# A change to a kernel

A Trainium2 kernel in Tile. Each change is traced through the code before it is run; then its result is given, and at the end why.

## The inputs

From the reference program:

~~~python
D_MODEL = 1024
BATCH = 1
SEQ = 2048
DEPTH = 2
HEAD_DIM = 64
Q_HEADS = 8
KV_HEADS = 2
GROUP = Q_HEADS // KV_HEADS
ATTN_WIDTH = Q_HEADS * HEAD_DIM
KV_WIDTH = KV_HEADS * HEAD_DIM
WINDOW = 128
BLOCK = 128
POOL_WIDTH = D_MODEL - ATTN_WIDTH
POOL_WINDOWS = (2, 4, 8, 16)
POOL_GROUPS = len(POOL_WINDOWS)
POOL_GC = POOL_WIDTH // POOL_GROUPS
EVEN_IN = ATTN_WIDTH + 2 * KV_WIDTH + ATTN_WIDTH + POOL_WIDTH + POOL_WIDTH
EVEN_MIX = ATTN_WIDTH + POOL_WIDTH
CONV_WIDTH = D_MODEL
CONV_K = 31
ODD_IN = 3 * CONV_WIDTH
EPS = 1e-6
NEG = -1e30
N_EVEN = (DEPTH + 1) // 2
N_ODD = DEPTH // 2
kernel_name = "hybrid_swa_pool_conformer_sandwich"
_drawn_inputs = setup_inputs
def setup_inputs(seed: int = 0) -> dict:
    key = jax.random.key(seed)
    ks = jax.random.split(key, 16)
    f32 = jnp.float32
    nrm = lambda k, shape, s: jax.random.normal(k, shape, f32) * s
    return {
        'x': nrm(ks[0], (BATCH, SEQ, D_MODEL), 1.0),
        'pre_norm': 1.0 + nrm(ks[1], (DEPTH, D_MODEL), 0.05),
        'post_norm': 1.0 + nrm(ks[2], (DEPTH, D_MODEL), 0.05),
        'a_w_in': nrm(ks[3], (N_EVEN, D_MODEL, EVEN_IN), D_MODEL ** -0.5),
        'a_sinks': nrm(ks[4], (N_EVEN, Q_HEADS), 0.5),
        'b_pool_w': nrm(ks[5], (N_EVEN, POOL_GROUPS, POOL_GC, POOL_GC), POOL_GC ** -0.5),
        'b_pool_scale': 1.0 + nrm(ks[6], (N_EVEN, POOL_WIDTH), 0.1),
        'ab_w_out': nrm(ks[7], (N_EVEN, EVEN_MIX, D_MODEL), EVEN_MIX ** -0.5),
        'c_w_in': nrm(ks[8], (N_ODD, D_MODEL, ODD_IN), D_MODEL ** -0.5),
        'c_dw_w': nrm(ks[9], (N_ODD, CONV_K, 1, CONV_WIDTH), CONV_K ** -0.5),
        'c_dw_b': nrm(ks[10], (N_ODD, CONV_WIDTH), 0.02),
        'c_ln_g': 1.0 + nrm(ks[11], (N_ODD, CONV_WIDTH), 0.05),
        'c_ln_b': nrm(ks[12], (N_ODD, CONV_WIDTH), 0.02),
        'c_w_out': nrm(ks[13], (N_ODD, CONV_WIDTH, D_MODEL), CONV_WIDTH ** -0.5),
    }
def setup_inputs(seed=0):
    import zlib
    import numpy as np
    out = dict(_drawn_inputs(seed))
    spreads = {}
    factors = {'a_sinks': 4.598, 'c_ln_b': 4.863}
    for name, (base, spread) in spreads.items():
        noise = np.random.default_rng([zlib.crc32(name.encode()), seed]).standard_normal(out[name].shape)
        drawn = base * np.exp(spread * noise) if base else spread * noise
        out[name] = __import__('jax').numpy.asarray(drawn.astype(out[name].dtype))
    for name, factor in factors.items():
        out[name] = (out[name] * factor).astype(out[name].dtype)
    return out
~~~

## The kernel

This version passes the check below. Parts that the changes do not touch are left out, as marked.

~~~python
import concourse.bass as bass
import concourse.tile as tile
from concourse import mybir
from concourse.masks import make_identity
F32 = mybir.dt.float32
F32R = mybir.dt.float32r
AF = mybir.ActivationFunctionType
ALU = mybir.AluOpType
PSUM = bass.MemoryType.PSUM
DRAM = bass.MemoryType.DRAM
P = 128
D = 1024
KT = D // P
S = 2048
TH = 1024
NH = S // TH
BL = 512
HB = 256
NB = TH // BL
PH = 8
SG = TH // PH
PB = PH // NB
EPS = 1e-6
CK = 31
HIST = CK - 1
NJ = (CK + PH - 1 + PH - 1) // PH
GPT = P // 16
WIN = (2, 4, 8, 16)
SLOT = 1056
DVE_CONV = (0, 1, 3, 5)
PE_CONV = tuple(i for i in range(KT) if i not in DVE_CONV)
POOL_ORDER = (("u", 3), ("g", 3), ("u", 2), ("g", 2), ("u", 1), ("g", 1), ("u", 0), ("g", 0))
CONV_ORDER = (0, 1, 2, 3, 4, 5, 6, 7)
SLOTS = {
# ... lines 35 to 37 left out
LAG = 1.5
MARGIN = 0.15
class Flow:
    def __init__(self):
        self.t = {"P": 0.0, "V": 0.0, "A": 0.0, "G": 0.0, "S": 0.0}
        self.dma = 0.0
        self.wrote = {}
        self.read = {}
        self.tasks = []
        self.seq = 0
    @staticmethod
    def keys(ap):
        row = list(ap.ap)[0][0]
        lo = ap.offset % row if row else ap.offset
        hi = lo + sum(abs(st) * (n - 1) for st, n in list(ap.ap)[1:])
        return [(ap.name, c) for c in range(lo // 256, hi // 256 + 1)]
# ... lines 54 to 84 left out
    def spawn(self, gen, prio):
        self.seq += 1
        task = [prio, self.seq, gen, 0.0]
        self.tasks.append(task)
        self.tasks.sort(key=lambda q: q[:2])
        return task
    def step(self, task):
        try:
            task[3] = next(task[2])
        except StopIteration:
            self.tasks.remove(task)
# ... lines 96 to 108 left out
    def pump(self):
        while self.once():
            pass
    def wait(self, cond):
        while not cond():
            if self.once():
                continue
            later = [q[3] for q in self.tasks if q[3] is not None and q[3] + MARGIN > self.t["P"]]
            later += [x - LAG for x in (self.t["V"], self.t["A"]) if x - LAG > self.t["P"] + 1e-6]
            if not later:
                raise RuntimeError("nothing can run")
            self.t["P"] = max(self.t["P"], min(later) + MARGIN) + 0.01
class Engine:
    def __init__(self, flow, key, obj):
        self.flow, self.key, self.obj = flow, key, obj
# ... lines 124 to 170 left out
def trunk_kernel(tc, a):
    nc = tc.nc
    flow = Flow()
    V, A, G, T, Q = (Engine(flow, k, e) for k, e in zip("VAGPS", (nc.vector, nc.scalar, nc.gpsimd, nc.tensor, nc.sync)))
    pools = []
    def pool(name, **kw):
        p = tc.tile_pool(name=name, bufs=1, **kw)
        pools.append(p)
        return p.__enter__()
    cp = pool("cp")
    sb = pool("sb")
    ps = pool("ps", space=PSUM)
# ... lines 183 to 187 left out
    shapes = {
        "t2": [P, BL], "wr": [P, KT, P], "wh": [P, KT, P], "wl": [P, KT, P], "xh": [P, BL], "xr": [P, BL], "ab": [P, 2, 2 * P],
        "st": [P, 6, 8], "ms": [P, 4], "rs": [P, 4], "rh": [P, 8],
    }
    def make(tag, cols, dt):
        avail[tag] -= 1
        count[0] += 1
        where = ps if tag in ("mm", "a0", "a1", "pt", "pv") else sb
        shape = [P, SLOT] if tag == "s4" else shapes.get(tag, [P, BL])
        t = where.tile(shape, dt, tag=tag, name=f"{tag}_{count[0]}", bufs=SLOTS[tag])
        owner[t.name] = tag
        if freed[tag]:
            at = freed[tag].pop(0)
            if tag != "s4":
                for c in range(8):
                    flow.read[(t.name, c)] = (at, "-")
        return t[:, :cols] if tag == "s4" else t
    def get(tag, cols=TH, dt=F32):
        while avail[tag] <= 0:
            yield None
        if tag in ("a0", "a1", "pt", "pv") and freed[tag]:
            at = freed[tag][0]
            while avail[tag] <= 0 or at + MARGIN > flow.t["P"]:
                yield at if avail[tag] > 0 else None
                if freed[tag]:
                    at = freed[tag][0]
        return make(tag, cols, dt)
    def grab(tag, cols=TH, dt=F32):
        flow.wait(lambda: avail[tag] > 0)
        return make(tag, cols, dt)
    def put(*tiles):
        for t in tiles:
            tag = owner.pop(t.name)
            at = 0.0
            for c in range(8):
                k = (t.name, c)
                at = max(at, flow.read.get(k, (0, 0))[0], flow.wrote.get(k, (0, 0))[0])
            freed[tag].append(at)
            freed[tag].sort()
            avail[tag] += 1
    def until(cond):
        while not cond():
            yield None
    def spread_tasks(gens, width, prio):
        live = [0]
        def run(g):
            yield from g
            live[0] -= 1
        for g in gens:
            yield from until(lambda: live[0] < width)
            live[0] += 1
            flow.spawn(run(g), prio)
        yield from until(lambda: live[0] == 0)
    def const(shape, name, src=None):
        t = cp.tile(shape, F32, tag=name, name=name)
        if src is not None:
            Q.dma_start(out=t, in_=src)
        return t
    def permuted(t):
        return t.rearrange("f (p s) -> f s p", p=PH)
    def natural(t):
        return t.rearrange("f (s p) -> f s p", p=PH)
    def cols(b):
        return slice(b * BL, (b + 1) * BL)
    x1 = [[dr.tile([KT, P, BL], F32, tag=f"x1_{h}_{b}", name=f"x1_{h}_{b}") for b in range(NB)] for h in range(NH)]
    wseq = []
# ... lines 254 to 262 left out
    def w_load(go):
        for n, (name, i) in enumerate(wseq):
            yield from until(lambda: len(go) >= min(n, NB))
            raw = yield from get("wr")
            wraw.append((name, i, raw, Q.dma_start(out=raw, in_=a[name][i])))
    def w_split():
        for n in range(len(wseq), 0, -1):
# ... lines 270 to 275 left out
            else:
                yield from until(lambda: n > KT or len(last) == KT * NB)
                wh = (yield from get("s4", TH, F32R)).rearrange("p (k f) -> p k f", k=KT)
                wl = (yield from get("s4", TH, F32R)).rearrange("p (k f) -> p k f", k=KT)
            yield A.activation(wh, raw, AF.Copy)
            V.tensor_tensor(out=wl, in0=raw, in1=wh.bitcast(F32), op=ALU.subtract)
            put(raw)
            wready.append((name, i, wh, wl))
    def take(name, i):
        flow.wait(lambda: wready)
        got = wready.pop(0)
        assert got[:2] == (name, i), (got[:2], name, i)
        return got[2:]
    def project(w, src, b, ready=None, part=slice(0, BL), order=tuple(range(KT))):
        wh, wl = w
        bank = grab("mm")
        out = bank[:, :part.stop - part.start]
        for k in order:
            if ready is not None:
                flow.wait(lambda: ready(k, b))
            hi, lo = (t[:, part] for t in src(k, b))
            T.matmul(out, wh[:, k, :], hi, start=k == order[0], stop=False)
            T.matmul(out, wh[:, k, :], lo, start=False, stop=False)
            T.matmul(out, wl[:, k, :], hi, start=False, stop=k == order[-1])
            flow.pump()
        return bank, flow.t["P"]
    def colstats(accs, eps, n=4):
        st = yield from get("pt")
        for c in range(n):
            for acc in accs:
                at = T.matmul(st[:, c:c + 1], acc[:, c * P:(c + 1) * P], ones[:, :1], start=acc is accs[0], stop=acc is accs[-1])
        put(*accs)
        yield at
        return (yield from root(st[:, :n], eps, st))
    def root(total, eps, st):
        n = total.shape[-1]
        ms = yield from get("ms")
        at = V.tensor_scalar(ms[:, :n], total, 1.0 / D, eps, op0=ALU.mult, op1=ALU.add)
        put(st)
        yield at
        rs = yield from get("rs")
        at = G.tensor_tensor(out=rs[:, :n], in0=ms[:, :n], in1=mhalf[:, :n], op=ALU.pow)
        put(ms)
        yield at
        rh = yield from get("rh", dt=F32R)
        at = V.tensor_copy(rh[:, :n], rs[:, :n])
        yield at
        at = V.tensor_tensor(out=rh[:, 4:4 + n], in0=rs[:, :n], in1=rh[:, :n].bitcast(F32), op=ALU.subtract)
        put(rs)
        yield at
        return rh
    def across(rh, n=4):
        bc = yield from get("pv")
        for c in range(n):
            for e in range(2):
                at = T.matmul(bc[:, c * P:(c + 1) * P], rh[:, 4 * e + c:4 * e + c + 1].broadcast_to([P, P]), identr, start=e == 0, stop=e == 1)
        put(rh)
        yield at
        return bc
    def spread(rh, tag="t2"):
        bc = yield from across(rh)
        t = yield from get(tag)
        at = A.activation(t, bc, AF.Copy)
        put(bc)
        yield at
        return t
    def sum_squares(box, src, lat=None):
        if box[0] is None:
            box[0] = yield from get("t2")
            yield A.activation(box[0], src, AF.Square)
        else:
            q = yield from get("t2")
            yield A.activation(q, src, AF.Square)
            V.tensor_tensor(out=box[0], in0=box[0], in1=q, op=ALU.add)
            put(q)
    def split(src, hi, lo, hv, lv, sv):
        yield A.activation(hv, sv, AF.Copy)
        V.tensor_tensor(out=lv, in0=sv, in1=hv.bitcast(F32), op=ALU.subtract)
    def x_stats(half, b):
        parts = yield from get("st")
        for c in range(4):
            for e in range(2):
# ... lines 358 to 363 left out
        at = V.tensor_tensor(out=tot, in0=parts[:, 0, :4], in1=parts[:, 1, :4], op=ALU.add)
# ... lines 365 to 367 left out
    def halves(t):
        return t[:, :BL], t[:, BL:]
    def pairs(tiles):
        return lambda k, b: halves(tiles[b][k])
    def wide(tiles):
        return lambda k, b: tuple(t[:, cols(b)] for t in tiles[k])
    def h_tile(layer, x, f, b, rb, hs, have, own):
        at = V.scalar_tensor_tensor(x, x, pre[:, layer, f:f + 1], rb, op0=ALU.mult, op1=ALU.mult)
        yield at
        t = yield from get("s4", TH, F32R)
        hs[b][f] = t
        hi, lo = halves(t)
        yield A.activation(hi, x, AF.Copy)
        V.tensor_tensor(out=lo, in0=x, in1=hi.bitcast(F32), op=ALU.subtract)
        have[b].add(f)
        if own:
            put(x)
    def h_load(layer, half, b, f, rb, hs, have):
        x = yield from get("xh")
        yield Q.dma_start(out=x, in_=a["xn"][half, b, f] if layer == 0 else x1[half][b][f])
        yield from h_tile(layer, x, f, b, rb, hs, have, True)
    rss = {}
    def early_stats(half):
        yield 60.0
        for b in range(NB):
            rss[half, b] = yield from x_stats(half, b)
    def prep(layer, half, hs, have, prio):
        for b in range(NB):
            key = (layer, half, b) if layer else (half, b)
            yield from until(lambda: key in rss)
            rb = yield from spread(rss[key])
            yield from spread_tasks([h_load(layer, half, b, f, rb, hs, have) for f in range(KT)], 2, prio)
            put(rb)
    def prep_first(b, hs, have, go):
        yield from until(lambda: len(go) == b)
        xt = []
        for j in range(KT // 2):
            t = yield from get("s4")
            at = Q.dma_start(out=t.rearrange("p (f t) -> p f t", f=2), in_=a["xn"][0, b, 2 * j:2 * j + 2].rearrange("f p t -> p f t"))
            xt += [(t[:, :BL], at), (t[:, BL:], at)]
        go.append(b)
        box = [None]
        def tile(f, x, at):
            yield at
            t = yield from get("s4", TH, F32R)
            hs[b][f] = t
            hi, lo = halves(t)
            yield A.activation(hi, x, AF.Copy, scale=pre[:, 0, f:f + 1])
            V.scalar_tensor_tensor(lo, x, pre[:, 0, f:f + 1], hi.bitcast(F32), op0=ALU.mult, op1=ALU.subtract)
            have[b].add(f)
        def squares(f, x, at):
            yield at
            yield from until(lambda: f in have[b])
            yield from sum_squares(box, x)
            if f % 2:
                put(xt[f - 1][0])
        flow.spawn(spread_tasks([tile(f, *x) for f, x in enumerate(xt)], 3, 1 + b), 1 + b)
        yield from spread_tasks([squares(f, *x) for f, x in enumerate(xt)], 1, 3 + b)
        yield flow.t["V"]
        rs = yield from colstats([box[0]], EPS)
        rb0[b] = yield from spread(rs, "xr")
    def scaled(bank, b):
        if b is None:
            return bank
        yield from until(lambda: b in rb0)
        t = yield from get("t2")
        yield V.tensor_tensor(out=t, in0=bank, in1=rb0[b], op=ALU.mult)
        put(bank)
        return t
    ident = const([P, P], "ident")
    make_identity(nc, ident)
    identr = cp.tile([P, P], F32R, tag="identr", name="identr")
    V.tensor_copy(identr, ident)
    ones = const([P, P], "ones")
    G.memset(ones, 1.0)
    mhalf = const([P, 4], "mhalf")
    G.memset(mhalf, -0.5)
    pre = const([P, 2, KT], "pre", a["pre"])
    hs, have = [{} for _ in range(NB)], [set() for _ in range(NB)]
    go = []
    rb0 = {}
    flow.spawn(w_load(go), 0)
    flow.spawn(w_split(), 0)
    for b in range(NB):
        flow.spawn(prep_first(b, hs, have, go), 1 + b)
    flow.wait(lambda: len(go) == NB)
    post = const([P, 2, KT], "post", a["post"])
    sinks = const([P, 8], "sinks", a["sinks"])
    nsink = const([P, 8], "nsink")
    icnt = const([P, 4, 16], "icnt", a["icnt"])
    pscale = const([P, 4], "pscale", a["pscale"])
    khc = [cp.tile([P, P], F32R, tag=f"khc{e}", name=f"khc{e}") for e in range(2)]
    klc = cp.tile([P, P], F32R, tag="klc", name="klc")
    vc = const([P, P], "vc")
    uc = const([P, 4, 16], "uc")
    dwn = const([P, len(DVE_CONV), CK], "dwn", a["dwn"])
    dwb = const([P, KT], "dwb", a["dwb"])
    dwbp = const([P, KT * GPT], "dwbp", a["dwbp"])
    lng = const([P, KT], "lng", a["lng"])
    lnb = const([P, KT], "lnb", a["lnb"])
    mask = const([P, 16], "mask", a["mask"])
    lng2 = const([P, KT], "lng2")
    lnb2 = const([P, KT], "lnb2")
    gc = const([P, len(DVE_CONV), HIST], "gc")
    gpc = const([P, len(PE_CONV), GPT, 4], "gpc")
    def constants():
        yield 30.0
        for t in (uc, gc, gpc):
            G.memset(t, 0.0)
        V.tensor_scalar(nsink, sinks, -1.0, None, op0=ALU.mult)
        V.tensor_scalar(dwb, dwb, 2.0, None, op0=ALU.mult)
        V.tensor_scalar(dwbp, dwbp, 2.0, None, op0=ALU.mult)
        V.tensor_scalar(lng2, lng, 0.5, None, op0=ALU.mult)
        V.tensor_scalar(lnb2, lnb, 0.5, None, op0=ALU.mult)
    flow.spawn(constants(), 1)
    def evac(bank, at, dst, box, sc=None):
        yield at
        if sc is None:
            A.activation(dst, bank, AF.Copy)
        else:
            yield from until(lambda: sc in rb0)
            V.tensor_tensor(out=dst, in0=bank, in1=rb0[sc], op=ALU.mult)
        put(bank)
        box[0] += 1
    def gate(z, at, out, box, sc=None):
        yield at
        z = yield from scaled(z, sc)
        th = yield from get("t2")
        yield A.activation(th, z, AF.Tanh, scale=0.5)
        V.scalar_tensor_tensor(out, th, 1.0, z, op0=ALU.add, op1=ALU.mult)
        put(th, z)
        box[0] += 1
    def put_mix(prod, mix, k, b, perm, done):
        if len(mix[k]) == 0:
            hi = yield from get("s4", TH, F32R)
            lo = yield from get("s4", TH, F32R)
            mix[k] += [hi, lo]
        hi, lo = mix[k]
        if perm:
            sl = slice(b * BL // PH, (b + 1) * BL // PH)
            hv, lv, pv = permuted(hi)[:, sl, :], permuted(lo)[:, sl, :], natural(prod)
        else:
            hv, lv, pv = hi[:, cols(b)], lo[:, cols(b)], prod
        yield A.activation(hv, pv, AF.Copy)
        V.tensor_tensor(out=lv, in0=pv, in1=hv.bitcast(F32), op=ALU.subtract)
        done.add((k, b))
    def rows(e):
        return slice(e * 64, (e + 1) * 64)
    def keys_done(bank, at, kh, kl, b, box, sc):
        yield at
        bank = yield from scaled(bank, sc)
        for e in range(2):
            A.activation(kh[e][rows(e), cols(b)], bank[rows(e), :], AF.Copy)
        for e in range(2):
            V.tensor_copy(kh[e][rows(1 - e), cols(b)], bank[rows(e), :])
        for e in range(2):
            V.tensor_tensor(out=kl[rows(e), cols(b)], in0=bank[rows(e), :], in1=kh[e][rows(e), cols(b)].bitcast(F32), op=ALU.subtract)
        put(bank)
        box[0] += 1
    def queries_done(bank, at, q, b, box, sc):
        yield at
        bank = yield from scaled(bank, sc)
        for e in range(2):
            at = A.activation(q[e][rows(e), cols(b)], bank[rows(e), :], AF.Copy)
        yield at
        for e in range(2):
            V.tensor_tensor(out=q[e][rows(1 - e), cols(b)], in0=bank[rows(e), :], in1=q[e][rows(e), cols(b)].bitcast(F32), op=ALU.subtract)
        put(bank)
        box[0] += 1
    def values_done(bank, at, v, b, box, sc):
        yield at
        vt = yield from scaled(bank, sc)
        if sc is None:
            vt = yield from get("t2")
            at = A.activation(vt, bank, AF.Copy)
            put(bank)
            yield at
        bk = yield from get("pt")
        for c in range(4):
            at = T.transpose(bk[:, c * P:(c + 1) * P], vt[:, c * P:(c + 1) * P], ident)
        put(vt)
        yield at
        A.activation(v[:, cols(b)], bk, AF.Copy)
        put(bk)
        box[0] += 1
    def w24(t):
        return t.rearrange("p (e b) -> p e b", e=2)
    def scores(half, i, q, sg, keys, v, mix, done, ready, ended):
        kh, kl = keys
        ab = yield from get("ab")
        yield Q.dma_start(out=ab, in_=a["abias"][:, 2 * i:2 * i + 2, :])
        left = [NB]
        for g4 in range(NB):
            yield from until(lambda: ready[0] > g4 and ready[1] >= NB)
            st = yield from get("st")
            rmax, nmx, sums, esk, den, rden = (st[:, j, :] for j in range(6))
            sc = []
            for _ in range(2):
                sc.append((yield from get("s4")))
            for b in range(4):
                blk = g4 * 4 + b
                alone = half == 0 and blk == 0
                c0 = P if alone else 0
                qs = slice(blk * P, (blk + 1) * P)
                bks = []
                for e in range(2):
                    bks.append((yield from get(f"a{e}")))
                for e in range(2):
                    def score(out, ks, hi, lo):
                        T.matmul(out, q[e][:, qs], hi[:, ks], start=True, stop=False)
                        return T.matmul(out, q[e][rows(e), qs], lo[rows(e), ks], start=False, stop=True)
                    bk = bks[e]
                    if blk > 0:
                        at = score(bk[:, :2 * P], slice((blk - 1) * P, (blk + 1) * P), kh[e], kl)
                    else:
                        if not alone:
                            score(bk[:, :P], slice(0, P), khc[e], klc)
                        at = score(bk[:, P:2 * P], slice(0, P), kh[e], kl)
                yield at
                for e in range(2):
                    so = sc[e][:, b * 2 * P + c0:(b + 1) * 2 * P]
                    at = V.tensor_tensor_reduce(
                        out=so, in0=bks[e][:, c0:2 * P], in1=ab[:, e, c0:], scale=0.125, scalar=-3.0e38,
                        op0=ALU.add, op1=ALU.max, accum_out=rmax[:, e * 4 + b:e * 4 + b + 1])
                    put(bks[e])
                yield at
            ns = nsink[:, 2 * i:2 * i + 2].unsqueeze(2).broadcast_to([P, 2, 4])
            sk = sinks[:, 2 * i:2 * i + 2].unsqueeze(2).broadcast_to([P, 2, 4])
            V.scalar_tensor_tensor(w24(nmx), w24(rmax), -1.0, ns, op0=ALU.mult, op1=ALU.min)
            V.tensor_tensor(out=w24(esk), in0=w24(nmx), in1=sk, op=ALU.add)
            flow.spawn(weighted(half, i, g4, st, sc, sg, v, mix, done, ready, left, (*q, sg), ended), 2)
        put(ab)
    def weighted(half, i, g4, st, sc, sg, v, mix, done, ready, left, own, ended):
        rmax, nmx, sums, esk, den, rden = (st[:, j, :] for j in range(6))
        yield flow.t["V"]
        for b in range(4):
            c0 = P if half == 0 and g4 == 0 and b == 0 else 0
            for e in range(2):
                so = sc[e][:, b * 2 * P + c0:(b + 1) * 2 * P]
                j = e * 4 + b
                at = A.activation(so, so, AF.Exp, bias=nmx[:, j:j + 1], scale=1.0, accum_out=sums[:, j:j + 1])
            yield flow.t["P"]
        yield A.activation(esk, esk, AF.Exp)
        V.tensor_tensor(out=den, in0=sums, in1=esk, op=ALU.add)
        at = V.reciprocal(rden, den)
        for b in range(4):
            c0 = P if half == 0 and g4 == 0 and b == 0 else 0
            for e in range(2):
                so = sc[e][:, b * 2 * P + c0:(b + 1) * 2 * P]
                j = e * 4 + b
                at = V.tensor_scalar(so, so, rden[:, j:j + 1], None, op0=ALU.mult)
            if b == 0:
                first = at
            yield flow.t["P"]
        put(st)
        yield first
        pv = yield from get("pv")
        for b in range(4):
            blk = g4 * 4 + b
            c0 = P if half == 0 and blk == 0 else 0
            pt = yield from get("pt")
            for e in range(2):
                for c in range(c0 // P, 2):
                    at = T.transpose(pt[:, (2 * e + c) * P:(2 * e + c + 1) * P], sc[e][:, (b * 2 + c) * P:(b * 2 + c + 1) * P], ident)
            yield at
            pe = yield from get("t2")
            if c0:
                for e in range(2):
                    at = A.activation(pe[:, (2 * e + 1) * P:(2 * e + 2) * P], pt[:, (2 * e + 1) * P:(2 * e + 2) * P], AF.Copy)
# ... lines 637 to 640 left out
            for e in range(2):
                for c in range(c0 // P, 2):
                    kb = blk - 1 + c
                    vt = vc if kb < 0 else v[:, kb * P:(kb + 1) * P]
                    at = T.matmul(pv[e * 64:(e + 1) * 64, b * P:(b + 1) * P], vt[:, rows(e)], pe[:, (2 * e + c) * P:(2 * e + c + 1) * P], start=c == c0 // P, stop=c == 1)
            put(pe)
        put(*sc)
        yield at
        yield from until(lambda: ready[2] > g4)
        prod = yield from get("t2")
        at = V.tensor_tensor(out=prod, in0=pv, in1=sg[:, cols(g4)], op=ALU.mult)
        put(pv)
        yield at
        yield from put_mix(prod, mix, i, g4, True, done)
        put(prod)
        left[0] -= 1
# ... lines 657 to 659 left out
    def pooling(half, g, u, sg, mix, done, ready):
        w = WIN[g]
        pw = yield from get("ab")
        Q.dma_start(out=pw[:, 0, :P], in_=a["poolw"][:, g, :])
        yield from until(lambda: ready[0][0] == NB)
        if half + 1 < NH:
            G.tensor_copy(uc[:, g, :], u[:, TH:])
        cur, width = u, 1
        while width < w:
            nxt = yield from get("s4", TH + 16)
            lo = 16 - (w - 2 * width)
            at = V.tensor_tensor(out=nxt[:, lo:], in0=cur[:, lo:], in1=cur[:, lo - width:TH + 16 - width], op=ALU.add)
            if cur is not u:
                put(cur)
            cur, width = nxt, 2 * width
            yield at
        pl = yield from get("s4")
        at = V.scalar_tensor_tensor(pl, cur[:, 16:], 1.0 / w, u[:, 16:], op0=ALU.mult, op1=ALU.subtract)
        if half == 0:
            V.tensor_tensor(out=pl[:, :16], in0=cur[:, 16:32], in1=icnt[:, g, :], op=ALU.mult)
            at = V.tensor_tensor(out=pl[:, :16], in0=pl[:, :16], in1=u[:, 16:32], op=ALU.subtract)
        put(cur, u)
        yield at
        bks = []
        for b in range(NB):
            bks.append((yield from get(f"a{b}")))
            at = T.matmul(bks[b], pw[:, 0, :P], pl[:, cols(b)], start=True, stop=True)
        put(pl, pw)
        yield at
        yield from until(lambda: ready[1][0] == NB)
        for b in range(NB):
            prod = yield from get("t2")
            at = V.scalar_tensor_tensor(prod, bks[b], pscale[:, g:g + 1], sg[:, cols(b)], op0=ALU.mult, op1=ALU.mult)
            put(bks[b])
            yield at
            yield from put_mix(prod, mix, 4 + g, b, True, done)
            put(prod)
        put(sg)
    def inproj0(half, hs, have):
        mix = [[] for _ in range(KT)]
        done = set()
        ended = [0]
        sc = [None if half else b for b in range(NB)]
        kh, kl = [grab("s4", TH, F32R) for _ in range(2)], grab("s4", TH, F32R)
        v = grab("s4")
        kr, vr = [0], [0]
        def release():
            yield from until(lambda: ended[0] == 4)
            if half + 1 < NH:
                for c, t in zip((*khc, klc), (*kh, kl)):
                    A.activation(c, t[:, TH - P:].bitcast(F32), AF.Copy)
                A.activation(vc, v[:, TH - P:], AF.Copy)
            put(*kh, kl, v)
        kv = [("k", 0), ("v", 0), ("k", 1), ("v", 1)] if half == 0 else [("k", 0), ("k", 1), ("v", 0), ("v", 1)]
        w = {}
        for n, (x, b) in enumerate(kv):
            if x not in w:
                w[x] = take("wa", 4 if x == "k" else 5)
            out = project(w[x], pairs(hs), b, lambda k, b: k in have[b])
            flow.spawn(keys_done(*out, kh, kl, b, kr, sc[b]) if x == "k" else values_done(*out, v, b, vr, sc[b]), 0)
            if b == NB - 1:
                put(*w[x])
        for i in range(4):
            flow.wait(lambda: ended[0] >= i - 1)
            q, sg = [grab("s4", TH, F32R) for _ in range(2)], grab("s4")
            qr, gr = [0], [0]
            class Ready:
                def __init__(self, qr, gr):
                    self.qr, self.gr = qr, gr
                def __getitem__(self, j):
                    return (self.qr[0] if kr[0] == NB else 0, vr[0], self.gr[0])[j]
            w = take("wa", i)
            flow.spawn(scores(half, i, q, sg, (kh, kl), v, mix, done, Ready(qr, gr), ended), 2)
            for b in range(NB):
                flow.spawn(queries_done(*project(w, pairs(hs), b), q, b, qr, sc[b]), 0)
            put(*w)
            w = take("wa", 6 + i)
            for b in range(NB):
                flow.spawn(gate(*project(w, pairs(hs), b), sg[:, cols(b)], gr, sc[b]), 0)
            put(*w)
        rd = {}
        for x, g in POOL_ORDER:
            w = take("wa", (10 if x == "u" else 14) + g)
            if x == "u":
                u, sg = grab("s4", TH + 16), grab("s4")
                rd[g] = [[0], [0], sg]
                G.tensor_copy(u[:, :16], uc[:, g, :])
# ... lines 747 to 749 left out
            else:
                for b in range(NB):
                    flow.spawn(gate(*project(w, pairs(hs), b), rd[g][2][:, cols(b)], rd[g][1], sc[b]), 0)
            put(*w)
        for h in hs:
# ... lines 755 to 759 left out
    def post_tile(layer, half, b, f, y, rb, box):
        xr = yield from get("xr")
        at = Q.dma_start(out=xr, in_=a["xp"][half, b, f] if layer == 0 else x1[half][b][f])
        V.scalar_tensor_tensor(y, y, post[:, layer, f:f + 1], rb, op0=ALU.mult, op1=ALU.mult)
        yield at
        at = V.tensor_tensor(out=y, in0=y, in1=xr, op=ALU.add)
        put(xr)
        yield at
        Q.dma_start(out=x1[half][b][f] if layer == 0 else a["out"][half, b, f], in_=y)
        if layer == 0:
            yield from sum_squares(box, y)
    def post_norm(layer, half, b, ys, acc, prio):
        rs = yield from colstats([acc], EPS * (4.0 if layer == 0 else 16.0))
        rb = yield from spread(rs)
        box = [None]
        for j in range(KT // 2):
            fs = (2 * j, 2 * j + 1)
            yield from spread_tasks([post_tile(layer, half, b, f, ys[f], rb, box) for f in fs], 2, prio)
            put(ys[2 * j])
        put(rb)
        if layer == 0:
            yield flow.t["V"]
            rss[1, half, b] = yield from colstats([box[0]], EPS)
    def out_done(bank, at, f, ys, box, n):
        yield at
        yield from until(lambda: len(ys) >= f)
        if f % 2 == 0:
            pair = yield from get("s4")
            ys += [pair[:, :BL], pair[:, BL:]]
        y = ys[f]
        A.activation(y, bank, AF.Copy)
        yield from sum_squares(box, bank)
        put(bank)
        n[0] += 1
# ... lines 794 to 811 left out
            def finish(b=b, ys=ys, box=box, n=n):
                yield from until(lambda: n[0] == KT)
                yield flow.t["V"]
                yield from post_norm(layer, half, b, ys, box[0], 1)
# ... lines 816 to 821 left out
    def last_done(bank, at, f, ys, box, n):
        yield at
        z = bank[:, :HB]
        if f == KT - 1:
            q = yield from get("t2")
            yield A.activation(q[:, :HB], z, AF.Square)
            box.append(q)
        A.activation(ys[f // 4][:, f % 4 * HB:(f % 4 + 1) * HB], z, AF.Copy, scale=post[:, 1, f:f + 1])
        if f < KT - 1:
            q = yield from get("t2")
            yield A.activation(q[:, :HB], z, AF.Square)
            if f == 0:
                box.append(q)
            else:
                V.tensor_tensor(out=box[0][:, :HB], in0=box[0][:, :HB], in1=q[:, :HB], op=ALU.add)
# ... lines 837 to 839 left out
    def last_norm(half, b, part, ys, xs, box, n):
        yield from until(lambda: n[0] == KT)
        bc = yield from across((yield from colstats(box, 16.0 * EPS, HB // P)), HB // P)
        rb = bc[:, :HB].unsqueeze(1).broadcast_to([P, 2, HB])
        for j in range(KT // 2):
            cs = slice(j % 2 * BL, (j % 2 + 1) * BL)
            y = ys[j // 2][:, cs]
            y2 = y.rearrange("p (f t) -> p f t", f=2)
            V.tensor_tensor(out=y2, in0=y2, in1=rb, op=ALU.mult)
            yield V.tensor_tensor(out=y, in0=y, in1=xs[j // 2][:, cs], op=ALU.add)
            Q.dma_start(out=a["out"][half, b, 2 * j:2 * j + 2, :, part].rearrange("f p t -> p f t"), in_=y2)
        put(bc, *ys, *xs)
    def last_block(half, b, src, ready):
        ws = []
        for c0 in range(0, BL, HB):
            part = slice(c0, c0 + HB)
            ys, xs = [grab("s4") for _ in range(2)], [grab("s4") for _ in range(2)]
            for j in range(2):
                Q.dma_start(out=xs[j].rearrange("p (f t) -> p f t", f=4), in_=x1[half][b][4 * j:4 * j + 4, :, part].rearrange("f p t -> p f t"))
            box, n = [], [0]
            for f in range(KT):
                if c0 == 0:
                    ws.append(take("wo1", f))
                flow.spawn(last_done(*project(ws[f], src, b, ready, part=part), f, ys, box, n), 0)
            flow.spawn(last_norm(half, b, part, ys, xs, box, n), 0)
        for w in ws:
            put(*w)
    def conv_dve(i, slot, gl, cfs, made):
        acc = []
        for _ in range(2):
            acc.append((yield from get("s4")))
        V.tensor_scalar(acc[0], gl[:, 0:TH], dwn[:, slot, 0:1], dwb[:, i:i + 1], op0=ALU.mult, op1=ALU.add)
        yield flow.t["P"]
        V.tensor_scalar(acc[1], gl[:, 1:1 + TH], dwn[:, slot, 1:2], None, op0=ALU.mult)
        for k in range(2, CK):
            yield flow.t["P"]
            r = acc[k % 2]
            V.scalar_tensor_tensor(r, gl[:, k:k + TH], dwn[:, slot, k:k + 1], r, op0=ALU.mult, op1=ALU.add)
        put(gl)
        cf = yield from get("s4")
        yield flow.t["P"]
        at = V.tensor_tensor(out=permuted(cf), in0=natural(acc[0]), in1=natural(acc[1]), op=ALU.add)
        put(*acc)
        yield at
        yield from add_conv(i, cf, cfs, made)
    def add_conv(i, cf, cfs, made):
        cfs[i] = cf
        made.append(cf)
        if len(made) == 2:
            cfs["sum"] = yield from get("s4")
            yield G.tensor_tensor(out=cfs["sum"], in0=made[0], in1=made[1], op=ALU.add)
        elif len(made) > 2:
            yield G.tensor_tensor(out=cfs["sum"], in0=cfs["sum"], in1=cf, op=ALU.add)
        cfs["n"] += 1
    def conv_pe(half, i, gl, cfs, made):
        g = yield from get("s4", GPT * (SG + 4))
        gv = g.rearrange("x (r s) -> x r s", r=GPT)
        G.tensor_copy(gv[:, :, 0:4], gpc[:, PE_CONV.index(i)])
        ab = yield from get("ab")
        wq = ab.rearrange("x e k -> x (e k)")[:, :GPT * NJ * PH].rearrange("x (r k) -> x r k", r=GPT)
        Q.dma_start(out=wq, in_=a["wq"][i])
        for r in range(GPT):
# ... lines 902 to 904 left out
        if half + 1 < NH:
            G.tensor_copy(gpc[:, PE_CONV.index(i)], gv[:, :, SG:])
        cf = yield from get("s4")
        ended = [0]
        def group(r, bk):
            tt = yield from get("s4", NJ * P)
            tv = tt.rearrange("x (j c p) -> x j c p", j=NJ, c=16)
            yield V.tensor_tensor(
                out=tv, in0=mask.unsqueeze(1).unsqueeze(3).broadcast_to([P, NJ, 16, PH]),
                in1=wq[:, r, :].rearrange("x (j p) -> x j p", j=NJ).unsqueeze(2).broadcast_to([P, NJ, 16, PH]), op=ALU.mult)
            for j in range(NJ):
                at = T.matmul(bk[:, (r % 4) * SG:(r % 4 + 1) * SG], tt[:, j * P:(j + 1) * P], gv[:, r, 4 - j:4 - j + SG], start=j == 0, stop=j == NJ - 1)
            put(tt)
            ended[0] = at
        for o in range(2):
            bk = yield from get(f"a{o}")
            yield from spread_tasks([group(o * 4 + r4, bk) for r4 in range(4)], 2, 2)
            yield ended[0]
            co = yield from get("t2")
            for r4 in range(4):
                r = o * 4 + r4
                at = A.activation(co[:, r4 * SG:(r4 + 1) * SG], bk[:, r4 * SG:(r4 + 1) * SG], AF.Identity, bias=dwbp[:, i * GPT + r:i * GPT + r + 1], scale=1.0)
            put(bk)
            yield at
            for r4 in range(4):
                r = o * 4 + r4
                at = Q.dma_start(out=cf[16 * r:16 * (r + 1), :].rearrange("c (q s) -> c q s", q=PH), in_=co[:, r4 * SG:(r4 + 1) * SG])
            put(co)
        put(g, ab)
        yield at
        yield from add_conv(i, cf, cfs, made)
    def tanh_of(bank, at, ths, b):
        yield at
        th = yield from get("t2")
        A.activation(th, bank, AF.Tanh, scale=0.5)
        put(bank)
        ths[b] = th
    def glu(bank, at, ths, b, gv, n):
        yield at
        yield from until(lambda: b in ths)
        th = ths[b]
        at = V.scalar_tensor_tensor(
            gv[:, b * PB:(b + 1) * PB, :], th.rearrange("f (p s) -> f p s", p=PB), 1.0,
            bank.rearrange("f (p s) -> f p s", p=PB), op0=ALU.add, op1=ALU.mult)
        put(th, bank)
        n[0] = at
        n[1] += 1
    def after_glu(half, i, gl, n, cfs, made):
        yield from until(lambda: n[1] == NB)
        yield n[0]
        if i in DVE_CONV:
            slot = DVE_CONV.index(i)
            if half + 1 < NH:
                G.tensor_copy(gc[:, slot, :], gl[:, TH:])
            flow.spawn(conv_dve(i, slot, gl, cfs, made), 4)
        else:
            flow.spawn(conv_pe(half, i, gl, cfs, made), 2)
    def norm_block(b, cfs, rbs):
        yield from until(lambda: cfs["n"] == KT)
        yield flow.t["G"]
        mean = yield from get(f"a{b}")
        yield T.matmul(mean, ones, cfs["sum"][:, cols(b)], start=True, stop=True)
        box = [None]
        def one(k):
            c = cfs[k][:, cols(b)]
            yield V.scalar_tensor_tensor(c, mean, -1.0 / D, c, op0=ALU.mult, op1=ALU.add)
            yield from sum_squares(box, c)
        yield from spread_tasks([one(k) for k in range(KT)], 2, 1 + b)
        put(mean)
        yield flow.t["V"]
        rs = yield from colstats([box[0]], 4.0 * EPS)
        rbs[b] = yield from spread(rs)
    def apply(k, b, cfs, rbs, sgs, ready, mix, done, left):
        yield from until(lambda: b in rbs and ready[k, b][0])
        c = cfs[k][:, cols(b)]
        yield V.tensor_tensor(out=c, in0=c, in1=rbs[b], op=ALU.mult)
        th = yield from get("t2")
        A.activation(th, c, AF.Tanh, bias=lnb2[:, k:k + 1], scale=lng2[:, k:k + 1])
        yield A.activation(c, c, AF.Identity, bias=lnb[:, k:k + 1], scale=lng[:, k:k + 1])
        V.scalar_tensor_tensor(c, th, 1.0, c, op0=ALU.add, op1=ALU.mult)
        put(th)
        g = sgs[k // 2, b]
        yield V.tensor_tensor(out=c, in0=c, in1=halves(g)[k % 2], op=ALU.mult)
        t = yield from get("s4", TH, F32R)
        mix[b][k] = t
        hi, lo = halves(t)
        yield A.activation(hi, c, AF.Copy)
        V.tensor_tensor(out=lo, in0=c, in1=hi.bitcast(F32), op=ALU.subtract)
        done.add((k, b))
        for tile, key in ((g, (k // 2, b)), (cfs[k], k)):
            left[key] = left.get(key, 0) + 1
            if left[key] == 2:
                put(tile)
    def norms(cfs, rbs, sgs, ready, mix, done):
        left = {}
        def block(b):
            yield from norm_block(b, cfs, rbs)
            yield from spread_tasks([apply(k, b, cfs, rbs, sgs, ready, mix, done, left) for k in range(KT)], 3, 1 + b)
            put(rbs[b])
        for b in range(NB):
            flow.spawn(block(b), 1 + b)
        yield from until(lambda: len(rbs) == NB)
        put(cfs["sum"])
    def inproj1(half, hs, have):
        cfs = {"n": 0}
        made = []
        mix = [{} for _ in range(NB)]
        done = set() if half + 1 < NH else last
        for i in CONV_ORDER:
# ... lines 1014 to 1018 left out
            dve = i in DVE_CONV
            gl = grab("s4", TH + HIST if dve else TH)
            if dve:
                G.tensor_copy(gl[:, :HIST], gc[:, DVE_CONV.index(i), :])
# ... lines 1023 to 1028 left out
            put(*w)
            flow.spawn(after_glu(half, i, gl, n, cfs, made), 1)
        rbs, sgs, ready = {}, {}, {(k, b): [0] for k in range(KT) for b in range(NB)}
        flow.spawn(norms(cfs, rbs, sgs, ready, mix, done), 1)
        for k in range(KT):
            w = take("wc", 16 + k)
            for b in range(NB):
                if k % 2 == 0:
                    sgs[k // 2, b] = grab("s4")
                flow.spawn(gate(*project(w, pairs(hs), b), halves(sgs[k // 2, b])[k % 2], ready[k, b]), 0)
            put(*w)
# ... lines 1040 to 1058 left out
def _tiles(w):
    k, f = w.shape
    return w.reshape(k // P, P, f // P, P).transpose(2, 1, 0, 3)
def kernel(**inputs):
# ... lines 1063 to 1065 left out
    def vec(v):
        return v.reshape(-1, P).T
# ... lines 1068 to 1086 left out
    consts = {
        "abias": (-8.0 * slopes[None, :, None] * dist[:, None, :]).astype(np.float32),
        "icnt": np.broadcast_to(np.stack([1.0 / np.minimum(t + 1, w) for w in WIN])[None], (P, 4, 16)).astype(np.float32),
        "mask": np.repeat(np.eye(16, dtype=np.float32), PH, axis=0),
    }
    dwb = inputs["c_dw_b"][0]
    arrays = {
# ... lines 1094 to 1101 left out
        "wo1": _tiles(inputs["c_w_out"][0]),
        "sinks": np.broadcast_to(inputs["a_sinks"][0][pair][None], (P, 8)),
        "poolw": inputs["b_pool_w"][0].transpose(1, 0, 2),
        "pscale": vec(inputs["b_pool_scale"][0]),
# ... lines 1106 to 1112 left out
    }
    nc = bacc.Bacc("TRN2", target_bir_lowering=False, num_devices=1)
    feeds, aps = {}, {}
    for name, v in arrays.items():
        v = np.ascontiguousarray(v)
        feeds[f"in_{name}"] = v
        aps[name] = nc.dram_tensor(f"in_{name}", v.shape, mybir.dt.from_np(v.dtype), kind="ExternalInput").ap()
    aps["out"] = nc.dram_tensor("out_y", (NH, NB, KT, P, BL), F32, kind="ExternalOutput").ap()
# ... lines 1121 to 1128 left out
~~~

## The check

Each version is built for the chip and then run in the instruction-level simulator with its race detector on. The run must end, and the outputs must be finite and agree with the reference within bounds. A version can fail by a data race, a semaphore race, a deadlock, NaN or inf, wrong values, a read of memory that it has not written, or a refusal by the build. The simulator fills memory that was never written with NaN and refuses most reads of bytes that still belong to an earlier tile. Tile gives a tile its slot at its first write; tiles of one tag take their slots in the order in which the code first writes them, while other ready work may be reordered; a deadlock over slots is found when the kernel is built.

## Change 1, to the kernel above

~~~diff
--- before.py
+++ after.py
@@ -303,7 +303,7 @@
         st = yield from get("pt")
         for c in range(n):
             for acc in accs:
-                at = T.matmul(st[:, c:c + 1], acc[:, c * P:(c + 1) * P], ones[:, :1], start=acc is accs[0], stop=acc is accs[-1])
+                at = T.matmul(st[:, c:c + 1], acc[:, c * P:(c + 1) * P], ones, start=acc is accs[0], stop=acc is accs[-1])
         put(*accs)
         yield at
         return (yield from root(st[:, :n], eps, st))
@@ -438,7 +438,7 @@
     make_identity(nc, ident)
     identr = cp.tile([P, P], F32R, tag="identr", name="identr")
     V.tensor_copy(identr, ident)
-    ones = const([P, P], "ones")
+    ones = const([P, 1], "ones")
     G.memset(ones, 1.0)
     mhalf = const([P, 4], "mhalf")
     G.memset(mhalf, -0.5)
@@ -457,7 +457,7 @@
     icnt = const([P, 4, 16], "icnt", a["icnt"])
     pscale = const([P, 4], "pscale", a["pscale"])
     khc = [cp.tile([P, P], F32R, tag=f"khc{e}", name=f"khc{e}") for e in range(2)]
-    klc = cp.tile([P, P], F32R, tag="klc", name="klc")
+    klc = [cp.tile([P, P], F32R, tag=f"klc{e}", name=f"klc{e}") for e in range(2)]
     vc = const([P, P], "vc")
     uc = const([P, 4, 16], "uc")
     dwn = const([P, len(DVE_CONV), CK], "dwn", a["dwn"])
@@ -521,7 +521,8 @@
         for e in range(2):
             V.tensor_copy(kh[e][rows(1 - e), cols(b)], bank[rows(e), :])
         for e in range(2):
-            V.tensor_tensor(out=kl[rows(e), cols(b)], in0=bank[rows(e), :], in1=kh[e][rows(e), cols(b)].bitcast(F32), op=ALU.subtract)
+            for r in range(2):
+                V.tensor_tensor(out=kl[e][rows(r), cols(b)], in0=bank[rows(e), :], in1=kh[e][rows(e), cols(b)].bitcast(F32), op=ALU.subtract)
         put(bank)
         box[0] += 1
     def queries_done(bank, at, q, b, box, sc):
@@ -569,28 +570,25 @@
                 alone = half == 0 and blk == 0
                 c0 = P if alone else 0
                 qs = slice(blk * P, (blk + 1) * P)
-                bks = []
-                for e in range(2):
-                    bks.append((yield from get(f"a{e}")))
+                bank = yield from get(f"a{b % 2}")
                 for e in range(2):
                     def score(out, ks, hi, lo):
                         T.matmul(out, q[e][:, qs], hi[:, ks], start=True, stop=False)
-                        return T.matmul(out, q[e][rows(e), qs], lo[rows(e), ks], start=False, stop=True)
-                    bk = bks[e]
+                        return T.matmul(out, q[e][:, qs], lo[:, ks], start=False, stop=True)
+                    bk = bank[:, e * 2 * P:(e + 1) * 2 * P]
                     if blk > 0:
-                        at = score(bk[:, :2 * P], slice((blk - 1) * P, (blk + 1) * P), kh[e], kl)
+                        at = score(bk, slice((blk - 1) * P, (blk + 1) * P), kh[e], kl[e])
                     else:
                         if not alone:
-                            score(bk[:, :P], slice(0, P), khc[e], klc)
-                        at = score(bk[:, P:2 * P], slice(0, P), kh[e], kl)
+                            score(bk[:, :P], slice(0, P), khc[e], klc[e])
+                        at = score(bk[:, P:], slice(0, P), kh[e], kl[e])
                 yield at
                 for e in range(2):
                     so = sc[e][:, b * 2 * P + c0:(b + 1) * 2 * P]
                     at = V.tensor_tensor_reduce(
-                        out=so, in0=bks[e][:, c0:2 * P], in1=ab[:, e, c0:], scale=0.125, scalar=-3.0e38,
+                        out=so, in0=bank[:, e * 2 * P + c0:(e + 1) * 2 * P], in1=ab[:, e, c0:], scale=0.125, scalar=-3.0e38,
                         op0=ALU.add, op1=ALU.max, accum_out=rmax[:, e * 4 + b:e * 4 + b + 1])
-                    put(bks[e])
-                yield at
+                put(bank)
             ns = nsink[:, 2 * i:2 * i + 2].unsqueeze(2).broadcast_to([P, 2, 4])
             sk = sinks[:, 2 * i:2 * i + 2].unsqueeze(2).broadcast_to([P, 2, 4])
             V.scalar_tensor_tensor(w24(nmx), w24(rmax), -1.0, ns, op0=ALU.mult, op1=ALU.min)
@@ -700,16 +698,16 @@
         done = set()
         ended = [0]
         sc = [None if half else b for b in range(NB)]
-        kh, kl = [grab("s4", TH, F32R) for _ in range(2)], grab("s4", TH, F32R)
+        kh, kl = [grab("s4", TH, F32R) for _ in range(2)], [grab("s4", TH, F32R) for _ in range(2)]
         v = grab("s4")
         kr, vr = [0], [0]
         def release():
             yield from until(lambda: ended[0] == 4)
             if half + 1 < NH:
-                for c, t in zip((*khc, klc), (*kh, kl)):
+                for c, t in zip((*khc, *klc), (*kh, *kl)):
                     A.activation(c, t[:, TH - P:].bitcast(F32), AF.Copy)
                 A.activation(vc, v[:, TH - P:], AF.Copy)
-            put(*kh, kl, v)
+            put(*kh, *kl, v)
         kv = [("k", 0), ("v", 0), ("k", 1), ("v", 1)] if half == 0 else [("k", 0), ("k", 1), ("v", 0), ("v", 1)]
         w = {}
         for n, (x, b) in enumerate(kv):
@@ -963,7 +961,7 @@
         yield from until(lambda: cfs["n"] == KT)
         yield flow.t["G"]
         mean = yield from get(f"a{b}")
-        yield T.matmul(mean, ones, cfs["sum"][:, cols(b)], start=True, stop=True)
+        yield T.matmul(mean, ones.broadcast_to([P, P]), cfs["sum"][:, cols(b)], start=True, stop=True)
         box = [None]
         def one(k):
             c = cfs[k][:, cols(b)]
~~~

### Trace

1. The diff, hunk by hunk.
- `colstats`: moving operand `ones[:, :1]` becomes `ones`.
- `ones` shrinks from [128,128] to [128,1].
- `klc` becomes two [128,128] F32R tiles in `cp`.
- `keys_done`: `kl[e]` is written in both row halves, four subtracts instead of two.
- `scores`: one bank per block, tag `a{b % 2}`, with both heads in it at columns e·256. The second matmul contracts over 128 rows instead of 64. `put(bank)` comes once, and `yield at` after the reduces is removed.
- `inproj0`: `kl` becomes two `s4` tiles; `release` copies and puts four key tiles.
- `norm_block`: the stationary operand is `ones.broadcast_to([P, P])`.

2. `ones`. In `colstats` the moving operand is [128,1] before and after, and `G.memset(ones, 1.0)` writes the whole tile. In `norm_block` the stationary operand has free step 0, in fp32. `across` already uses such an access pattern as stationary, `rh[...].broadcast_to([P, P])`, but in F32R. Partitions still come from dim 0, and every column reads 1.0, so the product is the same column sum. Whether the builder accepts step 0 for plain fp32, the Trainium skill does not say; this stays an open risk. Other readers of `ones` may sit in `x_stats`, whose deciding lines are left out.

3. Contents of the operands. `queries_done` writes hi(q_e) to `q[e][rows(e)]` and lo(q_e) to `q[e][rows(1 - e)]`. `kh[e]` holds hi(k_e) in both halves. The new loop:
- e=0, r=0: out rows 0-63, inputs rows 0-63.
- e=0, r=1: out rows 64-127, inputs rows 0-63.
- e=1, r=0: out rows 0-63, inputs rows 64-127.
- e=1, r=1: out rows 64-127, inputs rows 64-127.

Are all bytes written? Both halves are written for `cols(0)` and `cols(1)`, so all 128×1024 elements of each `kl[e]` are covered. `scores` waits on `ready[0] > g4`, which returns 0 until `kr[0] == NB`, so the writes precede the reads in the trace.

4. Legality of the shifted subtract. With `sc` None, `bank` is PSUM, giving one PSUM input and one SBUF input. With `sc` set, `bank` is a `t2` tile, and both SBUF inputs start at `rows(e)`, the same quadrant, so the different-quadrant rule does not apply. Only the output moves by 64 partitions, and each operand takes its partitions from its own dim 0. The neighbours on the Vector queue are the `tensor_copy` writes into `kh[e][rows(1 - e)]`; the subtracts read `kh[e][rows(e)]`, written by the ScalarE copy, a tile dependency Tile tracks.

5. The score value. First matmul: qhi·khi + qlo·khi. Old second matmul: qhi·klo over 64 rows. New second matmul: qhi·klo + qlo·klo over 128 rows. The total is (qhi+qlo)·(khi+klo), the full product, with one tiny term added and none counted twice.

6. Two accumulation groups in one bank. Does head 1's `start=True` destroy head 0's partial sum? The Trainium skill's "PSUM — Partial Sum Buffer" says a first matmul clears the written-bits of the whole bank, not the data, and breaks only a group still open.
- blk=1, b=1, tag `a1`: e=0 start and stop on columns 0-255, then e=1 start and stop on 256-511. Head 0 is closed before head 1 opens, and its data stays readable.
- half=1, blk=0, tag `a0`: four groups at 0-127, 128-255, 256-383, 384-511, each a start followed at once by its stop.
- half=0, blk=0 (`alone`): only 128-255 and 384-511 are written. The reads are `bank[:, e*2*P + c0:(e+1)*2*P]` with c0=128, namely 128-255 and 384-511, so unwritten columns are skipped.
- blk=7, b=3, tag `a1`: `ks` = 768..1023, inside TH.

No `yield` and no `flow.pump()` lies inside the `for e` loop, so no other task's matmuls are traced between start and stop. The Trainium skill's "TensorE: Matmul & The Clock Gate" states that matmuls start and end in program order. The accumulate onto the same columns follows its start as a write-after-write on one tile. Could head 1's start be scheduled between head 0's pair? Head 0's second matmul needs `kl[0]`, head 1's first needs `kh[1]`. All four write one bank tile and Tile's overlap tracking is per bank, which keeps same-bank TensorE instructions in queue order. 512 fp32 columns fill exactly one 2 KiB bank.

7. Row tiles in one bank. Two heads now share a bank, and writes from different row tiles into one bank would collide. With the old `rows(e)` operands, head 0 and head 1 would have used different row tiles. The new line `T.matmul(out, q[e][:, qs], lo[:, ks], start=False, stop=True)` uses all 128 rows, so every write to the bank comes from the full array, and the hazard is removed by the same hunk.

8. TensorE writes against Vector reads. Both reduces are traced after all matmuls of the block and read the same tile, so Tile orders them after the writes. `put(bank)` follows both reduces in the trace. The next tile of that tag is made at b+2 through `get`, and its slot is released only after the accessors of the earlier tile finish.

9. The removed `yield at`. It only paced the `Flow` model; no semaphore goes with it. `nmx` reads `rmax` after the reduces through the `st` tile dependency. `scores` now holds one `a` tag at a time instead of two, which lessens contention with `pooling`. Each bank is first written right after its `get`, with no yield between, so write order matches allocation order.

10. The carry. `zip((*khc, *klc), (*kh, *kl))` pairs four with four. `klc[e]` gets all 128 rows of `kl[e][:, 896:1024]`, written in step 3. It is first read at half=1, blk=0. `put(*kh, *kl, v)` returns five tiles for five grabs.

11. Space. `ones` falls from 512 B to 4 B per partition before padding, and a second `klc` adds 512 B, so the net growth is at most the padded size of the small tile. The base total cannot be formed, since `SLOTS` is left out.

12. Slot pressure. Attention now holds one more `s4` tile until `ended[0] == 4`. Live at the peak: `hs` 16, keys and values 5, `q`/`sg` 3 per head pair with up to two pairs in flight, `sc` 2 per group, `mix` growing by 2 per k. `get` and `grab` stall while `avail` is zero, and `Flow.wait` raises "nothing can run" if no task advances. The count in `SLOTS` is left out, so no printed line shows a shortage. `kl[1]` is first written in `keys_done` after `kl[0]`, while `avail` has already reserved its slot.

13. Weighing. No printed line produces a certain fault. Possible ones, in order met: exhaustion of `s4` at build, then refusal of the fp32 broadcast stationary; both rest on unseen lines or builder behaviour. The riskiest new access is the shared score bank, closed by each `score` call ending its group before the next start and by the 128-row second matmul. The forecast is a pass.

Verdict before the run: it passes the check (chance of passing: 66 in 100).

### Result

The version passed the check.

## Why change 1 passed

A near version failed with a data race:

~~~text
PsumBankConflict: PSUM bank conflict (core 0): PE WRITE(a0_94_501) and the earlier PE WRITE(a0_94_501) both use PSUM bank 6, partitions 0-31, and nothing orders them: the earlier instruction is PE instruction #166 and engine PE is only synchronized with PE instructions through #152. PSUM collision: two Tensor Engine matmuls from different row tiles (stationary operands at SBUF partitions 0 and 64, tiling mode 64x128) write the same PSUM bank quadrant (partitions 0-127 and 0-127) without ordering. The PE array runs different row tiles of one tiling mode concurrently; on trn2 this is NRT error 1004 (PSUM_COLLISION) at 4 or more fp32 columns per matmul and silently wrong sums at 1-2 columns.
[cut]
~~~

From that version to this one (the hunks that bear on the fault; 3 others are left out):

~~~diff
--- before.py
+++ after.py
@@ -458,5 +458,5 @@
     pscale = const([P, 4], "pscale", a["pscale"])
     khc = [cp.tile([P, P], F32R, tag=f"khc{e}", name=f"khc{e}") for e in range(2)]
-    klc = cp.tile([P, P], F32R, tag="klc", name="klc")
+    klc = [cp.tile([P, P], F32R, tag=f"klc{e}", name=f"klc{e}") for e in range(2)]
     vc = const([P, P], "vc")
     uc = const([P, 4, 16], "uc")
@@ -522,5 +522,6 @@
             V.tensor_copy(kh[e][rows(1 - e), cols(b)], bank[rows(e), :])
         for e in range(2):
-            V.tensor_tensor(out=kl[rows(e), cols(b)], in0=bank[rows(e), :], in1=kh[e][rows(e), cols(b)].bitcast(F32), op=ALU.subtract)
+            for r in range(2):
+                V.tensor_tensor(out=kl[e][rows(r), cols(b)], in0=bank[rows(e), :], in1=kh[e][rows(e), cols(b)].bitcast(F32), op=ALU.subtract)
         put(bank)
         box[0] += 1
@@ -574,12 +575,12 @@
                     def score(out, ks, hi, lo):
                         T.matmul(out, q[e][:, qs], hi[:, ks], start=True, stop=False)
-                        return T.matmul(out, q[e][rows(e), qs], lo[rows(e), ks], start=False, stop=True)
+                        return T.matmul(out, q[e][:, qs], lo[:, ks], start=False, stop=True)
                     bk = bank[:, e * 2 * P:(e + 1) * 2 * P]
                     if blk > 0:
-                        at = score(bk, slice((blk - 1) * P, (blk + 1) * P), kh[e], kl)
+                        at = score(bk, slice((blk - 1) * P, (blk + 1) * P), kh[e], kl[e])
                     else:
                         if not alone:
-                            score(bk[:, :P], slice(0, P), khc[e], klc)
-                        at = score(bk[:, P:], slice(0, P), kh[e], kl)
+                            score(bk[:, :P], slice(0, P), khc[e], klc[e])
+                        at = score(bk[:, P:], slice(0, P), kh[e], kl[e])
                 yield at
                 for e in range(2):
@@ -698,5 +699,5 @@
         ended = [0]
         sc = [None if half else b for b in range(NB)]
-        kh, kl = [grab("s4", TH, F32R) for _ in range(2)], grab("s4", TH, F32R)
+        kh, kl = [grab("s4", TH, F32R) for _ in range(2)], [grab("s4", TH, F32R) for _ in range(2)]
         v = grab("s4")
         kr, vr = [0], [0]
@@ -704,8 +705,8 @@
             yield from until(lambda: ended[0] == 4)
             if half + 1 < NH:
-                for c, t in zip((*khc, klc), (*kh, kl)):
+                for c, t in zip((*khc, *klc), (*kh, *kl)):
                     A.activation(c, t[:, TH - P:].bitcast(F32), AF.Copy)
                 A.activation(vc, v[:, TH - P:], AF.Copy)
-            put(*kh, kl, v)
+            put(*kh, *kl, v)
         kv = [("k", 0), ("v", 0), ("k", 1), ("v", 1)] if half == 0 else [("k", 0), ("k", 1), ("v", 0), ("v", 1)]
         w = {}
~~~

The riskiest place is `bank = yield from get(f"a{b % 2}")`, which puts both heads in one PSUM bank, at columns 0-255 and 256-511. The rule that decides the case comes from the message and from the Trainium skill's "PSUM — Partial Sum Buffer": TensorE writes from different row tiles must not reach one bank at the same time, and queue order does not separate them.

The near version shared the bank but kept `T.matmul(out, q[e][rows(e), qs], lo[rows(e), ks], start=False, stop=True)`. Its stationary operands are 64 rows at partition 0 (e=0) and partition 64 (e=1), which matches "SBUF partitions 0 and 64, tiling mode 64x128" on `a0_94_501`. Both writes in the message are on that one tile, and the second matmuls of e=0 and e=1 are the only printed 64-row writes to an `a0` tile, so the pair is one of each. The original kernel has the same line; there `bks[e]` gave each head its own bank, `a0` or `a1`.

This version uses `q[e][:, qs], lo[:, ks]`, so every write to the bank comes from the full 128-row array. It reads lo(k_e) from both row halves, which `kl[e][rows(r), cols(b)]` writes and the two `klc` tiles carry into the second half. The extra qlo·klo term completes the product. Each `score` call closes its group before the next `start=True`, so clearing the written-bits loses nothing. On a chip: not run.

The trace in hindsight. The forecast was right. Step 7 decided it, naming the hazard the near version hit and the line that removes it; steps 3, 5 and 6 supported it. One sentence of step 6 needs a limit: from Tile's per-bank overlap tracking two TensorE writes to one bank get queue order and nothing more. Queue order suffices here only because step 7 excludes row tiles. Step 2 leaned on the F32R broadcast in `across` and on left-out `x_stats` lines; steps 11 and 12 rested on the left-out `SLOTS`. The pass settles these for the build and simulator: the fp32 `ones.broadcast_to([P, P])` was accepted, space sufficed, and the extra `s4` tile caused no deadlock over slots. It settles nothing about the chip.

To carry over. When a change packs the outputs of several matmuls into one PSUM bank, check the partition range of each stationary operand: 64-row operands at partitions 0 and 64 are different row tiles and collide when they run in one tiling mode, write the same bank quadrant and nothing orders them, while full 128-row operands do not. If the contraction is widened to avoid this, check that the added rows are written and that the added term belongs in the product.
